# A change to a kernel

A Trainium2 kernel in raw Bass. Each change is traced through the code before it is run; then its result is given, and at the end why.

## The inputs

From the reference program:

~~~python
D_MODEL = 1024
BATCH = 1
SEQ = 256
DEPTH = 1
FOURIER_GROUPS = 4
FOURIER_GROUP_DIM = 128
D_FOURIER = FOURIER_GROUPS * FOURIER_GROUP_DIM
D_CONV = D_MODEL
CONV_WIDTH = 3
N_BRANCHES = 2
D_IN_PROJ = D_FOURIER + 3 * D_CONV + N_BRANCHES * D_MODEL
N_EXPERTS = 16
EC_CAPACITY = 2
D_EXPERT = 2048
N_MOD = 6
RMS_EPS = 1e-6
PLE_DIM = 256
HEAD_DIM = 64
DIFF_HEADS = 4
DIFF_QK = 2 * HEAD_DIM
DIFF_V = 2 * HEAD_DIM
DIFF_WIDTH = DIFF_HEADS * DIFF_V
DIL_HEADS = 8
DIL_WIDTH = DIL_HEADS * HEAD_DIM
DIL_PATTERNS = ((128, 1), (512, 4), (2048, 16))
MIX_WIDTH = DIFF_WIDTH + DIL_WIDTH
Q_BLOCK = 128
NORM_EPS = 1e-6
MASK_VALUE = -1e30
IN_SPLIT_SIZES = (
    DIFF_HEADS * DIFF_QK,
    DIFF_HEADS * DIFF_QK,
    DIFF_WIDTH,
    DIL_WIDTH,
    DIL_WIDTH,
    DIL_WIDTH,
    MIX_WIDTH,
)
IN_WIDTH = sum(IN_SPLIT_SIZES)
IN_SPLIT_IDX = tuple(int(v) for v in np.cumsum(IN_SPLIT_SIZES)[:-1])
_drawn_inputs = setup_inputs
def setup_inputs(seed=0):
    out = dict(first_inputs(seed))
    for name, value in second_inputs(seed + 1).items():
        if name != "x":
            out[name + "_2"] = value
    return out
def setup_inputs(seed=0):
    import zlib
    import numpy as np
    out = dict(_drawn_inputs(seed))
    spreads = {}
    factors = {'b_ada': 2.724,
     'g_norm_mix': 6.513,
     'b_gate': 8.0,
     'g_norm_moe': 8.0,
     'b_router': 8.0,
     'g_final': 2.761,
     'mix_norm_g_2': 4.783,
     'diff_q_norm_g_2': 8.0,
     'diff_k_norm_g_2': 8.0,
     'lambda_q1_2': 4.313,
     'lambda_k1_2': 3.138,
     'lambda_k2_2': 2.794,
     'diff_sub_norm_g_2': 8.0,
     'dil_q_norm_g_2': 8.0,
     'dil_k_norm_g_2': 8.0,
     'ple_norm_g_2': 8.0}
    for name, (base, spread) in spreads.items():
        noise = np.random.default_rng([zlib.crc32(name.encode()), seed]).standard_normal(out[name].shape)
        drawn = base * np.exp(spread * noise) if base else spread * noise
        out[name] = __import__('jax').numpy.asarray(drawn.astype(out[name].dtype))
    for name, factor in factors.items():
        out[name] = (out[name] * factor).astype(out[name].dtype)
    return out
~~~

## The kernel

This version passes the check below. Parts that the changes do not touch are left out, as marked.

~~~python
from contextlib import ExitStack
import numpy as np
import concourse.bass as bass
from concourse import mybir
F32 = mybir.dt.float32
F32R = mybir.dt.float32r
ALU = mybir.AluOpType
ACT = mybir.ActivationFunctionType
AX = mybir.AxisListType
P = 128
SEQ, D = 256, 1024
TT = SEQ // P
KD = D // P
BANK = 512
DF = 512
FG = DF // P
NE, CAP, DE = 16, 32, 2048
SLOT = 2048
RING = 16
# ... lines 20 to 22 left out
DH = 64
# ... lines 24 to 26 left out
HEAD_SLOTS = ADA0 + WIN + ADA1 + ADA2 + WF + WCO + WO
EXPERT_SLOTS = 24
HEAD_PARTS, HEAD_RING = 4, RING - 4
TAIL_ROOM, TAIL_PARTS = 8, 3
TAIL_RING = RING - TAIL_ROOM - TAIL_PARTS
FIRST_TAIL = HEAD_SLOTS + NE * EXPERT_SLOTS
# ... lines 33 to 41 left out
    before = (g[:, None] < g[None, :]).astype(np.float32)
# ... lines 43 to 58 left out
TAIL_UNITS = [("q_diff", 2), ("k_diff", 2), ("q_dil", 2), ("turn_q_diff", 0), ("turn_k_diff", 0), ("k_dil", 2),
# ... lines 60 to 71 left out
def build(nc, t, out):
    ctx = ExitStack()
    with ctx:
        def sem(name):
            return ctx.enter_context(nc.semaphore(name))
        BASE = 16512
        ring = nc.alloc_sbuf_tensor_at("ring", [P, RING, SLOT], F32, offset=BASE)
        ring_r = [nc.alloc_sbuf_tensor_at(f"ring_r{p}", [P, SLOT], F32R, offset=BASE + p * SLOT * 4) for p in range(RING)]
# ... lines 80 to 83 left out
        def own(n):
            at = top[0]
            top[0] += -(-n // 8) * 8
            return arena[:, at:at + n]
        def shaped(ap, **dims):
            names = list(dims)
            return ap.rearrange(f"p ({' '.join(names)}) -> p {' '.join(names)}", **dims)
        x = shaped(own(TT * D), t=TT, d=D)
        xr_at = top[0]
        xr_flat = own(TT * D)
        xr = shaped(xr_flat, t=TT, d=D)
        ht_at = top[0]
        ht_flat = own(TT * D)
        ht = shaped(ht_flat, k=KD, s=SEQ)
        small = own(P + P + CAP)
        ident, before, slot_no = small[:, 0:P], small[:, P:2 * P], small[:, 2 * P:2 * P + CAP]
# ... lines 100 to 106 left out
        stat = shaped(own(5 * 4 * TT), n=5, c=4, t=TT)
        half_sum = shaped(own(8), i=2, n=2, t=TT)
        lam_in = shaped(own(4 * DH), v=4, d=DH)
        lam_s = own(8)
# ... lines 111 to 113 left out
        cat_flat = own(2 * D)
        gm_row, gf_row = cat_flat[:, 0:D], cat_flat[:, D:2 * D]
        cat = shaped(cat_flat, t=TT, d=D)
        gfin = own(D)
        stage = top[0]
# ... lines 119 to 126 stand in the diff
        dftg = area(256, 256)
        vt = shaped(area(512, 1024), k=4, s=SEQ)
        cv = shaped(area(1536, 4 * 258), k=4, s=258)
        conv = shaped(area(2568, 1024), k=4, s=SEQ)
        st_hi, st_lo = parts("st_hi", stage + 3592, KD), parts("st_lo", xr_at, KD)
        norm_tmp = shaped(area(3592, 2048), k=KD, s=SEQ)
        ga = shaped(area(5640, 2048), k=KD, s=SEQ)
# ... lines 134 to 147 left out
        act_h = area(5888, BANK)
        act_t = shaped(area(6400, BANK), c=4, m=P)
        y = shaped(area(6912, 2 * BANK), n=2, c=BANK)
        wr = shaped(area(9736, P), k=KD, e=NE)
        br = area(8064, NE)
        logit = shaped(area(8080, 32), t=TT, e=NE)
        prob = shaped(area(8112, 32), t=TT, e=NE)
        sel = shaped(area(8144, 32), t=TT, e=NE)
        slot_of = shaped(area(8176, 32), t=TT, e=NE)
        route = shaped(area(8208, 8), c=4, t=TT)
        prob_t = area(8216, SEQ)
# ... lines 159 to 169 stand in the diff
        kt = [shaped(spare[:, 10240 + 1024 * i:11264 + 1024 * i], k=4, s=SEQ) for i in range(2)]
        v = shaped(spare[:, 12288:14336], t=TT, d=D)
        szt = shaped(spare[:, 14336:16384], k=KD, s=SEQ)
        s0_flat, wt_flat = area(0, 2048), area(2048, 2048)
# ... lines 174 to 180 left out
        pt = shaped(area(8192, 512), c=2, s=SEQ)
        gt = shaped(s0_flat, t=TT, d=D)
        def bank(b, **dims):
            return shaped(psum[:, b, :], **dims) if dims else psum[:, b, :]
        x_loaded, tables_loaded, vec_loaded, lam_loaded = (sem(n) for n in ("x_loaded", "tables_loaded", "vec_loaded", "lam_loaded"))
        gain_loaded, gain_turned, gain_ready = sem("gain_loaded"), sem("gain_turned"), sem("gain_ready")
        dft_loaded, side_loaded, bias_loaded = (sem(n) for n in ("dft_loaded", "side_loaded", "bias_loaded"))
        router_loaded, gate_bias_loaded = sem("router_loaded"), sem("gate_bias_loaded")
# ... lines 189 to 195 stand in the diff
        gate_row_done, gate_row_ready = sem("gate_row_done"), sem("gate_row_ready")
        squared, mean_ready, root_ready, xr_ready = (sem(n) for n in ("squared", "mean_ready", "root_ready", "xr_ready"))
        norm_turned, norm_act, norm_dve = sem("norm_turned"), sem("norm_act"), sem("norm_dve")
# ... lines 199 to 204 stand in the diff
        dve_chain, act_chain, pool_chain = sem("dve_chain"), sem("act_chain"), sem("pool_chain")
        logits_done, exp_ready, prob_ready, prob_turned = (sem(n) for n in ("logits_done", "exp_ready", "prob_ready", "prob_turned"))
        soft_in = sem("soft_in")
        mask_ready, mask_turned, sel_ready, slots_done, pick_ready = (sem(n) for n in ("mask_ready", "mask_turned", "sel_ready", "slots_done", "pick_ready"))
        gathered, xet_act, xet_dve = sem("gathered"), sem("xet_act"), sem("xet_dve")
        cur_ready, gw_turned, gwt_ready = sem("cur_ready"), sem("gw_turned"), sem("gwt_ready")
        sig_ready, gated, act_ready, act_turned, act_t_ready = (sem(n) for n in ("sig_ready", "gated", "act_ready", "act_turned", "act_t_ready"))
        y_act, y_dve, scattered = sem("y_act"), sem("y_dve"), sem("scattered")
        pt_turned, pt_ready = sem("pt_turned"), sem("pt_ready")
        lam_sums, lam_exps, lam_ready = sem("lam_sums"), sem("lam_exps"), sem("lam_ready")
        qk_squared, qk_mean, qk_root, qn_ready = (sem(n) for n in ("qk_squared", "qk_mean", "qk_root", "qn_ready"))
        scores_done, scores_read, max_ready, exps_done, w_ready = (sem(n) for n in ("scores_done", "scores_read", "max_ready", "exps_done", "w_ready"))
        sgz_ready, cat_ready, yt_ready = sem("sgz_ready"), sem("cat_ready"), sem("yt_ready")
        yt_hi_ready = sem("yt_hi_ready")
        gate_sig, out_ready, stored = sem("gate_sig"), sem("out_ready"), sem("stored")
# ... lines 220 to 226 left out
        first_slot = {f"ada0_{k}": k for k in range(KD)}
# ... lines 228 to 252 left out
        def place(s):
            if s < HEAD_SLOTS:
                return head_position(s), s // HEAD_RING + 1
            e = s - HEAD_SLOTS
            if s < FIRST_TAIL:
                return e % RING, head_loads(e % RING) + e // RING + 1
            n = s - FIRST_TAIL
            p = RING - TAIL_RING + n % TAIL_RING
            return p, head_loads(p) + NE * EXPERT_SLOTS // RING + n // TAIL_RING + 1
# ... lines 262 to 272 left out
        tail_split = list(range(FIRST_TAIL + 1, FIRST_TAIL + len(tail_stream)))
        split_no = {s: n for n, s in enumerate(head_split + tail_split)}
        part_place = {s: HEAD_RING + n % HEAD_PARTS for n, s in enumerate(head_split)}
# ... lines 276 to 278 left out
        def split_slots(units, after):
            seen, plan = 0, {}
            todo = [list(range(first_slot[name], first_slot[name] + n)) if n else [] for name, n in units] + [after]
            for u in range(len(units)):
                upto = next(n for n in range(u + 1, len(todo)) if todo[n])
                plan[u] = [s for n in range(max(seen, u) + 1, upto + 1) for s in todo[n]] if upto > seen else []
                seen = max(seen, upto)
            return plan
# ... lines 287 to 306 left out
            for j in range(2):
                eng.wait_ge(sems[2 * (u % 2) + j], u // 2 + 2)
        def gate_bank(c, tt):
            return (4 + c if c < 2 else c - 2) + 2 * tt
# ... lines 311 to 317 stand in the diff
            for s, src in enumerate(head_stream):
                if s == X_AFTER:
                    sp.dma_start(x, t["x"][0].rearrange("(t p) d -> p t d", p=P)).then_inc(x_loaded, 16)
                if s == 2:
# ... lines 322 to 324 left out
                sp.dma_start(slot_in(s, k=src.shape[1], n=src.shape[2]), src).then_inc(loaded[place(s)[0]], 16)
            with sp.Fori(0, NE // 2) as i:
                for h in range(2):
                    for j in range(EXPERT_SLOTS):
# ... lines 329 to 337 left out
                        sp.dma_start(slot_in(s, k=src.shape[1], n=src.shape[2]), src).then_inc(loaded[place(s)[0]], 16)
            for n, src in enumerate(tail_stream):
                s = FIRST_TAIL + n
                sp.wait_ge(slot_used, FIRST_TAIL - TAIL_RING + n + 1 if n < TAIL_RING else s - TAIL_RING + 1)
                sp.dma_start(slot_in(s, k=src.shape[1], n=src.shape[2]), src).then_inc(loaded[place(s)[0]], 16)
# ... lines 343 to 348 left out
        def _(pool):
# ... lines 350 to 352 left out
            for row, name in enumerate(("diff_q_norm_g_2", "diff_k_norm_g_2", "dil_q_norm_g_2", "dil_k_norm_g_2")):
                for half in range(2):
                    pool.dma_start(vec2[row:row + 1, half * DH:(half + 1) * DH], t[name]).then_inc(gain_loaded, 16)
            pool.dma_start(vec2[4:5, :], t["diff_sub_norm_g_2"]).then_inc(gain_loaded, 16)
            for n, name in enumerate(("lambda_q1_2", "lambda_k1_2", "lambda_q2_2", "lambda_k2_2")):
                pool.dma_start(lam_in[:, n, :], t[name][0].partition_broadcast(P)).then_inc(lam_loaded, 16)
# ... lines 359 to 362 left out
            with nc.allow_non_contiguous_dma(reason="64 B rows of the small router"):
# ... lines 364 to 366 left out
            await_bank(pool, "head", head_u["ya1"], 1)
            for row, q in ((gm_row, Q_GATE_M), (gf_row, Q_GATE_F)):
                pool.dma_start(row, t["b_ada"][0, q * P:q * P + D].partition_broadcast(P)).then_inc(gate_bias_loaded, 16)
# ... lines 370 to 375 stand in the diff
                    src = weigh_flat[:, tt, bass.ds(e * CAP, CAP)].unsqueeze(1).broadcast_to([P, 4, CAP])
                    nc.gpsimd.tensor_copy(gw_cur[h][:, tt], src).then_inc(cur_ready, 1)
            pool.wait_ge(xet_act, 4)
            pool.wait_ge(xet_dve, 4)
            pool.wait_ge(pick_ready, 4)
            take(0, 0)
            take(1, 1)
            with pool.Fori(0, NE // 2 - 1) as i:
                for h in range(2):
                    pool.wait_ge(slot_used, 2 * EXPERT_SLOTS * i + (HEAD_SLOTS + h * EXPERT_SLOTS + 16))
# ... lines 386 to 394 stand in the diff
            def end_first(ins):
                ins.then_inc(first_ready, 1)
            def end_second(ins, slots):
# ... lines 398 to 400 left out
                    ins.then_inc(second_ready, 1)
            def split_product(to, left, right, start, stop):
                mm(to, left[0], right[0], start=start, stop=False)
# ... lines 404 to 410 stand in the diff
                    w = split_slot(s + j, k=KD, n=HALF)
                    for c in range(2):
                        for k in range(KD):
# ... lines 414 to 435 left out
            def turn_norm(n, first_bank):
                turns = turned_norms.index(n)
                pe.wait_ge(xr_ready, 2 * turns + 2)
# ... lines 439 to 471 left out
            for u, (name, slots) in enumerate(HEAD_UNITS):
# ... lines 473 to 501 left out
                elif name in ("ya0", "ya1"):
                    await_read(pe, free, head_u["group"])
                    w = split_slot(first_slot[name], k=FG, n=BANK)
                    for j in range(2):
                        for c in range(2):
                            at = slice((2 * j + c) * P, (2 * j + c + 1) * P)
# ... lines 508 to 549 left out
            mm(psum[:, 3, 0:NE], before, sel[:, 0, :], start=True, stop=True)
            mm(psum[:, 3, NE:2 * NE], ones, sel[:, 0, :], start=True, stop=False)
            mm(psum[:, 3, NE:2 * NE], before, sel[:, 1, :], start=False, stop=True).then_inc(slots_done, 1)
            pe.wait_ge(pick_ready, 2)
            pe.wait_ge(rows_ready, 2)
            for k in range(KD):
# ... lines 556 to 565 stand in the diff
                for h in range(2):
                    def slot_wait(j):
                        s = HEAD_SLOTS + h * EXPERT_SLOTS + j
                        p, n = place(s)
# ... lines 570 to 719 left out
        def _(act):
            f = nc.scalar.activation
            count = [0]
            def link(ins):
                count[0] += 1
                ins.then_inc(act_chain, 1)
                act.wait_ge(act_chain, count[0])
# ... lines 727 to 739 left out
            def split_ahead(slots):
                for s in slots:
                    arrived(act, s)
                    if s in part_before:
                        act.wait_ge(slot_used, part_before[s] + 1)
                    f(ring_r[part_place[s]][:], ring[:, place(s)[0], :], ACT.Copy).then_inc(hi_ready, 1)
# ... lines 746 to 773 left out
            for q in range(4):
                act.wait_ge(norm_spread, q + 1)
                f(ht_hi[:, 2 * q:2 * q + 2, :], norm_tmp[:, 2 * q:2 * q + 2, :], ACT.Copy).then_inc(norm_hi, 1)
            split_ahead([first_slot["fourier_in"] + 1])
            for u, (name, _) in enumerate(HEAD_UNITS):
# ... lines 779 to 783 left out
                if name == "fourier_in":
                    await_bank(act, "head", u, 0)
                    f(u_rows[:, 0, :], bank(b), ACT.Copy).then_inc(free[b], 1)
                elif name in ("v0", "v1"):
                    await_bank(act, "head", u, 0)
                    f(vt[:, 0:2, :], bank(b, c=2, s=SEQ), ACT.Copy).then_inc(free[b], 1)
                elif name in ("seq01", "seq23"):
                    await_bank(act, "head", u, 0)
                    f(ab[:, 2 * (name == "seq23"), :], bank(b), ACT.Copy).then_inc(free[b], 1)
                elif name == "group":
                    for j in range(2):
                        await_bank(act, "head", u, j)
                        f(fm_hi[:, 2 * j:2 * j + 2, :], bank(b + j, c=2, s=SEQ), ACT.Copy).then_inc(fm_hi_ready, 1)
                elif name in ("b0", "b1"):
                    for j in range(2):
                        k = 4 * int(name[1]) + 2 * j
                        act.wait_ge(free[b + j], u // 2 + 2)
                        f(st_hi[:, k:k + 2, :], conv[:, 2 * j:2 * j + 2, :], ACT.Copy).then_inc(st_hi_ready, 1)
                elif name in ("yb0", "yb1"):
                    for j in range(2):
                        k = 4 * int(name[2]) + 2 * j
                        act.wait_ge(free[b + j], u // 2 + 2)
                        f(ht_hi[:, k:k + 2, :], ga[:, k:k + 2, :], ACT.Copy).then_inc(z_hi_ready, 1)
                elif name[:2] in ("ga", "gb"):
# ... lines 808 to 811 left out
                    for j in range(2):
                        await_bank(act, "head", u, j)
                        for c in range(2):
                            k = 4 * int(name[2]) + 2 * j + c
                            at = C_BGATE + (0 if name[:2] == "ga" else KD) + k
                            gate = ga[:, k, :] if name[:2] == "ga" else gb[k // 4][:, k % 4, :]
                            ins = f(gate, bank(b + j, c=2, s=SEQ)[:, c, :], ACT.Sigmoid, bias=col[:, at:at + 1])
                        ins.then_inc(free[b + j], 1)
            split_ahead([first_slot["w_o"] + 2, first_slot["w_o"] + 3])
            for n in range(2):
                for tt in range(TT):
                    act.wait_ge(x_ready, 2 * n + tt + 1)
# ... lines 824 to 829 stand in the diff
            f(lam_s[:, 2:4], lam_s[:, 0:2], ACT.Exp).then_inc(lam_exps, 1)
            for k in range(0, KD, 2):
                act.wait_ge(gathered, k + 1)
                f(xet[:, k, :], bank(4 + k % 4), ACT.Identity, scale=mod_a[:, KD + k:KD + k + 1],
                  bias=mod_t[:, Q_SHIFT_F + k:Q_SHIFT_F + k + 1]).then_inc(xet_act, 1)
            with act.Fori(0, NE // 2) as i:
                for h in range(2):
                    act.wait_ge(gw_turned, 2 * i + (h + 1))
                    f(gwt, bank(2, t=4, m=P)[:, 0:TT, :], ACT.Copy).then_inc(gwt_ready, 1)
# ... lines 839 to 841 left out
                    f(act_t, bank(0, c=4, m=P), ACT.Copy).then_inc(act_t_ready, 1)
                    act.wait_ge(slot_used, 2 * EXPERT_SLOTS * i + (HEAD_SLOTS + (h + 1) * EXPERT_SLOTS))
                    f(y[:, 0, :], bank(2), ACT.Copy).then_inc(y_act, 1)
            act.wait_ge(pt_turned, 1)
            f(pt, bank(3, c=2, s=SEQ), ACT.Copy).then_inc(pt_ready, 1)
# ... lines 847 to 849 left out
            for b in (0, 2):
                act.wait_ge(slot_used, first_slot["w_pp"] + 1)
                f(pp[:, b // 2, 0:BANK], bank(b), ACT.Copy).then_inc(tfree[b], 1)
            squares(3, lambda tt: act.wait_ge(x_ready, 8 + tt + 1))
            roots(3)
            split_ahead([first_slot["q_diff"] + 1])
            split_norm(2, 4, col[:, C_MIX2:C_MIX2 + KD])
            def exponentials(a):
                act.wait_ge(max_ready, a + 1)
                s = scores[a % 2]
                for hh in range(8):
                    ins = f(s[:, hh, :], s[:, hh, :], ACT.Exp, bias=soft[:, a, 0, hh:hh + 1], accum_out=soft[:, a, 1, hh:hh + 1])
# ... lines 862 to 868 stand in the diff
                        await_bank(act, "tail", u, tt)
                        if i:
                            act.wait_ge(qk_mean, i)
                        f(sqt[:, tt, :], bank(b + tt), ACT.Square).then_inc(qk_squared, 1)
                        f(qn[i][:, tt, :], bank(b + tt), ACT.Copy).then_inc(tfree[b + tt], 1)
# ... lines 874 to 883 left out
                elif name.startswith("turn_k"):
                    i = int(name == "turn_k_dil")
                    await_bank(act, "tail", u, 0)
                    f(kt[i][:, 0:2, :], bank(b, c=2, s=SEQ), ACT.Copy, scale=gain[:, 2 * i + 1:2 * i + 2]).then_inc(tfree[b], 1)
                elif name in ("v_diff", "v_dil"):
                    at = 512 * (name == "v_dil")
                    await_bank(act, "tail", u, 0)
                    f(v[:, 0, at:at + 512], bank(b), ACT.Copy).then_inc(tfree[b], 1)
                elif name in ("z0", "z1"):
                    n = int(name[1])
                    if n:
                        await_read(act, tfree, tail_u["z0"])
# ... lines 896 to 898 left out
                elif name.startswith(("turn_w", "turn_e")):
                    i = {"turn_w0": 0, "turn_w1": 8, "turn_e0a": 0, "turn_e0b": 8, "turn_e1a": 0, "turn_e1b": 8}[name]
                    await_bank(act, "tail", u, 0)
                    f(wt[:, i:i + 4, :], bank(b, i=4, m=P), ACT.Copy).then_inc(tfree[b], 1)
                elif name == "pv_diff":
                    for tt in range(TT):
                        await_bank(act, "tail", u, tt)
                        f(sqt[:, tt, :], bank(b + tt), ACT.Square).then_inc(qk_squared, 1)
                        f(cat[:, tt, 0:512], bank(b + tt), ACT.Copy).then_inc(tfree[b + tt], 1)
                    act.wait_ge(qk_mean, 5)
                    f(head_stat[:, 2, 0:8], head_stat[:, 1, 0:8], ACT.Sqrt).then_inc(qk_root, 1)
                elif name.startswith("turn_cat"):
                    for j in range(2):
# ... lines 912 to 917 stand in the diff
            for tt in range(TT):
                for n in range(2):
                    act.wait_ge(x_ready, 10 + 2 * tt + n + 1)
# ... lines 921 to 923 left out
            split_ahead([first_slot["w_gate"] + 2, first_slot["w_gate"] + 3])
# ... lines 925 to 929 left out
        def _(dve):
            count = [0]
            V = nc.vector
            def link(ins):
                count[0] += 1
                ins.then_inc(dve_chain, 1)
                dve.wait_ge(dve_chain, count[0])
            sums_before = [0, 2, 6, 8, 10]
            def norm_rows(n, halves=None):
# ... lines 939 to 941 left out
                V.tensor_scalar(stat[:, n, 1, :], stat[:, n, 0, :], 1.0 / D, EPS, ALU.mult, ALU.add).then_inc(mean_ready, 1)
                dve.wait_ge(root_ready, n + 1)
                link(V.reciprocal(stat[:, n, 3, :], stat[:, n, 2, :]))
            def norm_diagonal(n):
                for tt in range(TT):
                    V.tensor_scalar(diag_r[:, tt, :], ident, stat[:, n, 3, tt:tt + 1], None, ALU.mult).then_inc(xr_ready, 1)
            def spread_norm(n, first_bank, scale, shift, sems=None):
                for q in (1, 3):
                    dve.wait_ge(norm_turned, 4 * n + q + 1)
                    for c in range(2):
                        k = 2 * q + c
                        src = bank(first_bank + q, c=2, s=SEQ)[:, c, :]
                        if shift is None:
                            ins = V.tensor_scalar(ht[:, k, :], src, scale[:, k:k + 1], None, ALU.mult)
                        else:
                            ins = V.tensor_scalar(ht[:, k, :], src, scale[:, k:k + 1], shift[:, k:k + 1], ALU.mult, ALU.add)
# ... lines 958 to 963 stand in the diff
            def rest(to, whole, hi, ready):
                V.tensor_tensor(to, whole, hi.bitcast(F32), ALU.subtract).then_inc(ready, 1)
            def split_norm(first_bank, scale, at):
                for q in range(4):
                    dve.wait_ge(norm_hi, at + q + 1)
                    for c in range(2):
                        k = 2 * q + c
                        ins = V.scalar_tensor_tensor(ht_lo[:, k, :], bank(first_bank + q, c=2, s=SEQ)[:, c, :], scale[:, k:k + 1],
                                                     ht_hi[:, k, :].bitcast(F32), ALU.mult, ALU.subtract)
                    ins.then_inc(norm_lo, 1)
            def modulation_columns(b, from_bank):
                dve.wait_ge(mod_turned, b + 1)
                src = bank(from_bank, c=4, g=4, r=32)[:, :, :, 0].rearrange("p c g -> p g c")
                at = slice(16 * b, 16 * b + 16)
                link(V.tensor_tensor(shaped(mod_t[:, at], g=4, c=4), src, shaped(col[:, C_BADA + 16 * b:C_BADA + 16 * b + 16], g=4, c=4), ALU.add))
# ... lines 979 to 982 left out
            link(V.tensor_tensor(c_act, col[:, C_C:C_C + KD], sig_c, ALU.mult))
            V.tensor_copy(c_rep, c_act.unsqueeze(2).broadcast_to([P, KD, 32])).then_inc(c_ready, 1)
            dve.wait_ge(x_loaded, 16)
# ... lines 986 to 995 stand in the diff
            V.tensor_scalar(sub_gain, gain[:, 4:5], 1.0 - LAM_INIT, None, ALU.mult)
            modulation_columns(0, 5)
            V.scalar_tensor_tensor(mod_a[:, 0:KD], mod_t[:, Q_SCALE_M:Q_SCALE_M + KD], 1.0, col[:, C_GMIX:C_GMIX + KD],
                                   ALU.add, ALU.mult).then_inc(mod_ready, 1)
# ... lines 1000 to 1012 left out
            for u, (name, _) in enumerate(HEAD_UNITS):
# ... lines 1014 to 1028 left out
                elif name in ("c0", "c1"):
# ... lines 1030 to 1036 left out
                    for tap in range(3):
                        for c in range(4):
# ... lines 1039 to 1042 left out
                            else:
                                ins = V.scalar_tensor_tensor(conv[:, c, :], src, col[:, w:w + 1], conv[:, c, :], ALU.mult, ALU.add)
# ... lines 1045 to 1060 left out
                elif name in ("yb0", "yb1"):
                    await_read(dve, free, head_u["gb" + name[2]])
                    await_read(dve, free, head_u["ya" + name[2]])
                    for j in range(2):
# ... lines 1065 to 1068 left out
                        V.tensor_tensor(ga[:, k:k + 2, :], ga[:, k:k + 2, :], gate, ALU.add).then_inc(free[b + j], 1)
# ... lines 1070 to 1072 left out
                        rest(ht_lo[:, k:k + 2, :], ga[:, k:k + 2, :], ht_hi[:, k:k + 2, :], z_ready)
                    if name == "yb0":
                        modulation_columns(1, 6)
                        modulation_columns(2, 7)
# ... lines 1077 to 1082 stand in the diff
                    dve.wait_ge(gate_row_done, 2 * g + n + 1)
                    cols = slice(n * BANK, (n + 1) * BANK)
                    V.tensor_tensor(row[:, cols], bank(4 + 2 * g + n), row[:, cols], ALU.add).then_inc(gate_row_ready, 1)
            dve.wait_ge(gate_row_ready, 2)
            for n in range(2):
                dve.wait_ge(slot_used, first_slot["w_o"] + 2 * n + 2)
                for tt in range(TT):
                    b = 2 * tt + n
                    cols = slice(n * BANK, (n + 1) * BANK)
# ... lines 1092 to 1095 left out
                    V.tensor_tensor(x[:, tt, cols], x[:, tt, cols], mix_tmp[:, tt, :], ALU.add).then_inc(x_ready, 1)
            dve.wait_ge(x_ready, 4)
            norm_rows(1, halves=0)
# ... lines 1099 to 1106 stand in the diff
            link(V.tensor_reduce(route[:, 0, :], logit, AX.X, ALU.max))
            V.tensor_tensor(logit, logit, route[:, 0, :].unsqueeze(2).broadcast_to([P, TT, NE]), ALU.subtract).then_inc(soft_in, 1)
            dve.wait_ge(exp_ready, 1)
            link(V.tensor_reduce(route[:, 1, :], prob, AX.X, ALU.add))
            link(V.reciprocal(route[:, 2, :], route[:, 1, :]))
            V.tensor_tensor(prob, prob, route[:, 2, :].unsqueeze(2).broadcast_to([P, TT, NE]), ALU.mult).then_inc(prob_ready, 1)
# ... lines 1113 to 1117 left out
            V.tensor_scalar(left_t[0:NE, :], left_t[0:NE, :], 0.0, None, ALU.is_lt).then_inc(mask_ready, 1)
# ... lines 1119 to 1122 left out
            link(V.scalar_tensor_tensor(slot_of, sel, -UNPICKED, bank(3)[:, 0:32].rearrange("p (t e) -> p t e", t=TT), ALU.mult, ALU.add))
            for tt in range(TT):
                V.tensor_tensor(pick[:, tt], slot_of[:, tt, :].unsqueeze(2).broadcast_to([P, NE, CAP]),
                                slot_no.unsqueeze(1).broadcast_to([P, NE, CAP]), ALU.is_equal).then_inc(pick_ready, 1)
# ... lines 1127 to 1134 stand in the diff
                                ALU.mult, ALU.add).then_inc(xet_dve, 1)
            with dve.Fori(0, NE // 2) as i:
                for h in range(2):
# ... lines 1138 to 1141 left out
                    V.tensor_tensor(act_h, bank(1), sig_a, ALU.mult).then_inc(act_ready, 1)
                    dve.wait_ge(slot_used, 2 * EXPERT_SLOTS * i + (HEAD_SLOTS + (h + 1) * EXPERT_SLOTS))
                    V.tensor_copy(y[:, 1, :], bank(3)).then_inc(y_dve, 1)
            dve.wait_ge(scattered, NE)
            dve.wait_ge(gate_row_ready, 4)
            for tt in range(TT):
                for n in range(2):
                    cols = slice(n * BANK, (n + 1) * BANK)
                    link(V.tensor_tensor(y[:, n, :], bank(4 + 2 * tt + n), gf_row[:, cols], ALU.mult))
                    V.tensor_tensor(x[:, tt, cols], x[:, tt, cols], y[:, n, :], ALU.add).then_inc(x_ready, 1)
            dve.wait_ge(x_ready, 8)
            norm_rows(2)
            for tt in range(TT):
                V.scalar_tensor_tensor(x[:, tt, :], x[:, tt, :], stat[:, 2, 3, tt:tt + 1], gfin, ALU.mult, ALU.mult).then_inc(x_ready, 1)
            split_ahead([first_slot["q_diff"]])
            for b in (1, 3):
                dve.wait_ge(slot_used, first_slot["w_pp"] + 1)
                V.tensor_copy(pp[:, b // 2, BANK:2 * BANK], bank(b)).then_inc(tfree[b], 1)
# ... lines 1160 to 1167 left out
            def head_roots(n, width, heads, target):
# ... lines 1169 to 1173 left out
                V.tensor_scalar(head_stat[:, 1, 0:nh], head_stat[:, 0, 0:nh], 1.0 / width, EPS, ALU.mult, ALU.add).then_inc(qk_mean, 1)
                dve.wait_ge(qk_root, n + 1)
                link(V.reciprocal(head_stat[:, 3, 0:nh], head_stat[:, 2, 0:nh]))
                for tt in range(TT):
                    rows = target(tt).rearrange("p (h e) -> p h e", h=heads)
                    r = head_stat[:, 3, tt * heads:(tt + 1) * heads].unsqueeze(2).broadcast_to([P, heads, width])
                    V.tensor_tensor(rows, rows, r, ALU.mult).then_inc(qn_ready if n < 4 else cat_ready, 1)
            def score_max(a):
                s = scores[a % 2]
                dve.wait_ge(bias_loaded, 16)
                for j in range(4):
# ... lines 1185 to 1189 left out
                    V.scalar_tensor_tensor(s[:, 2 * j:2 * j + 2, :], bank(4 + j, c=2, s=SEQ), SCALE, pos, ALU.mult, ALU.add).then_inc(scores_read, 1)
                dve.wait_ge(scores_read, 4 * a + 4)
                V.tensor_reduce(soft[:, a, 0, :], s, AX.X, ALU.max, negate=True).then_inc(max_ready, 1)
            def diff_weights(a):
# ... lines 1194 to 1196 left out
                link(V.tensor_scalar(soft[:, a, 3, :], soft[:, a, 2, :], lam_s[:, 5:6], None, ALU.mult))
                for hh in range(4):
                    ins = V.tensor_scalar(s[:, 2 * hh, :], s[:, 2 * hh, :], soft[:, a, 2, 2 * hh:2 * hh + 1], None, ALU.mult)
                link(ins)
                for hh in range(4):
                    ins = V.scalar_tensor_tensor(s[:, 2 * hh, :], s[:, 2 * hh + 1, :], soft[:, a, 3, 2 * hh + 1:2 * hh + 2], s[:, 2 * hh, :],
                                                 ALU.mult, ALU.add)
# ... lines 1204 to 1210 stand in the diff
                    head_roots(i, DH, 8, lambda tt: qn[i][:, tt, :])
                elif name.startswith("turn_q"):
                    i = int(name == "turn_q_dil")
                    dve.wait_ge(memset_done, 7)
                    await_bank(dve, "tail", u, 1)
                    for c in range(2):
                        r = slice(c * DH, (c + 1) * DH)
# ... lines 1218 to 1223 left out
                elif name in ("v_diff", "v_dil"):
                    at = 512 * (name == "v_dil")
                    await_bank(dve, "tail", u, 1)
                    V.tensor_copy(v[:, 1, at:at + 512], bank(b + 1)).then_inc(tfree[b + 1], 1)
# ... lines 1228 to 1249 left out
                elif name.startswith("turn_cat"):
                    i = int(name[-1])
                    await_read(dve, tfree, tail_u[f"z{i}"])
                    for j in range(2):
                        await_bank(dve, "tail", u, j)
                        k = 4 * i + 2 * j
                        if i == 0:
                            ins = V.scalar_tensor_tensor(szt[:, k:k + 2, :], bank(b + j, c=2, s=SEQ), sub_gain, szt[:, k:k + 2, :], ALU.mult, ALU.mult)
                        else:
                            ins = V.tensor_tensor(szt[:, k:k + 2, :], bank(b + j, c=2, s=SEQ), szt[:, k:k + 2, :], ALU.mult)
                        ins.then_inc(tfree[b + j], 1)
                    for j in range(2):
# ... lines 1262 to 1267 stand in the diff
                    diff_weights(("k_dil", "v_dil").index(name))
            split_ahead([first_slot["w_out"] + 3, first_slot["w_gate"], first_slot["w_gate"] + 1])
            dve.wait_ge(slot_used, first_slot["w_out"] + 4)
            for tt in range(TT):
                for n in range(2):
                    cols = slice(n * BANK, (n + 1) * BANK)
                    V.tensor_tensor(x[:, tt, cols], x[:, tt, cols], bank(4 + 2 * tt + n), ALU.add).then_inc(x_ready, 1)
# ... lines 1275 to 1279 left out
            for c in range(4):
                cols = slice(c * HALF, (c + 1) * HALF)
                for tt in range(TT):
                    dve.wait_ge(gate_sig, 2 * c + tt + 1)
                    link(V.tensor_tensor(gt[:, tt, cols], gt[:, tt, cols], pp[:, tt, cols], ALU.mult))
                    V.tensor_tensor(x[:, tt, cols], x[:, tt, cols], gt[:, tt, cols], ALU.add).then_inc(out_ready, 1)
def vec_sources(t):
    found = [(C_C, t["c"].rearrange("b (k p) -> (b k) p", p=P))]
    for at, name in ((C_GMIX, "g_norm_mix"), (C_GMOE, "g_norm_moe"), (C_MIX2, "mix_norm_g_2"), (C_PLE, "ple_norm_g_2"),
                     (C_BADA, "b_ada"), (C_BGATE, "b_gate")):
# ... lines 1290 to 1310 left out
~~~

## The check

Each version is built for the chip and then run in the instruction-level simulator with its race detector on. The run must end, and the outputs must be finite and agree with the reference within bounds. A version can fail by a data race, a semaphore race, a deadlock, NaN or inf, wrong values, a read of memory that it has not written, or a refusal by the build. The simulator fills memory that was never written with NaN and refuses most reads of bytes that still belong to an earlier tile. The race detector takes semaphore waits and drains, with what follows from them, as order. Queue order serves between TensorE's matmuls and transposes, except in the row-tile case below; on another engine it does not order a compute instruction's write after an earlier compute instruction's read, whatever the distance. It also counts as data races, when nothing orders them, two engines on one PSUM bank and 32-partition quadrant, reads included; two matmuls from different row tiles of one tiling mode into one bank and quadrant; and two Pool instructions in which different Q7 cores both read or both write the same 16 partitions, the cores being counted from each operand's start partition. A wait on an engine's compute instruction covers its earlier compute instructions. Most reads of SBUF or PSUM bytes last written under another tensor's name are refused, padding included.

## Change 1, to the kernel above

~~~diff
--- before.py
+++ after.py
@@ -119,8 +119,10 @@
         def area(at, n):
             assert stage + at + n <= SIZE, stage + at + n - SIZE
             return arena[:, stage + at:stage + at + n]
+        def arena_at(at):
+            return BASE + (RING * SLOT + at) * 4
         def parts(name, at, k):
-            a = nc.alloc_sbuf_tensor_at(name, [P, k * SEQ], F32R, offset=BASE + (RING * SLOT + at) * 4)
+            a = nc.alloc_sbuf_tensor_at(name, [P, k * SEQ], F32R, offset=arena_at(at))
             return shaped(a[:], k=k, s=SEQ)
         ht_hi, ht_lo = parts("ht_hi", ht_at, KD), parts("ht_lo", stage + 7688, KD)
         c_rep = shaped(area(0, 256), k=KD, r=32)
@@ -159,11 +161,15 @@
         left_t = area(8472, SEQ)
         top8 = area(8728, 8)
         p_rows = shaped(area(8736, 512), t=TT, c=SEQ)
-        zero = act_h
-        pick = shaped(ht_flat[:, 0:1024], t=TT, e=NE, s=CAP)
+        rows_hi = shaped(nc.alloc_sbuf_tensor_at("rows_hi", [P, TT * D], F32R, offset=arena_at(xr_at))[:], t=TT, d=D)
+        rows_lo = shaped(nc.alloc_sbuf_tensor_at("rows_lo", [P, TT * D], F32R, offset=arena_at(stage + 5120))[:], t=TT, d=D)
+        rows_tmp = shaped(area(5120, TT * D), t=TT, d=D)
+        pick_r = nc.alloc_sbuf_tensor_at("pick_r", [P, TT * NE * CAP], F32R, offset=arena_at(ht_at))[:]
+        zero = nc.alloc_sbuf_tensor_at("zero", [P, BANK], mybir.dt.bfloat16, offset=arena_at(stage + 7424))[:]
+        pick = shaped(pick_r, t=TT, e=NE, s=CAP)
         weigh = shaped(ht_flat[:, 1024:2048], t=TT, e=NE, s=CAP)
         weigh_flat = shaped(ht_flat[:, 1024:2048], t=TT, n=NE * CAP)
-        pick_flat = shaped(ht_flat[:, 0:1024], t=TT, n=NE * CAP)
+        pick_flat = shaped(pick_r, t=TT, n=NE * CAP)
         spare = ring[:, 0:TAIL_ROOM, :].rearrange("p a b -> p (a b)")
         bias = shaped(spare[:, 0:6144], t=TT, h=12, s=SEQ)
         qz = [shaped(spare[:, 6144 + 2048 * i:8192 + 2048 * i], k=4, c=2, s=SEQ) for i in range(2)]
@@ -189,7 +195,7 @@
         loaded = [sem(f"slot{p}_loaded") for p in range(RING)]
         slot_used = sem("slot_used")
         memset_done = sem("memset_done")
-        hi_ready, lo_ready = sem("hi_ready"), sem("lo_ready")
+        hi_ready, lo_ready, lo_pool_ready = sem("hi_ready"), sem("lo_ready"), sem("lo_pool_ready")
         vec_turned, vec_ready = sem("vec_turned"), sem("vec_ready")
         sig_c_ready, c_ready = sem("sig_c_ready"), sem("c_ready")
         mod_rows_ready, mod_turned, mod_ready = sem("mod_rows_ready"), sem("mod_turned"), sem("mod_ready")
@@ -199,6 +205,7 @@
         norm_spread, norm_hi, norm_lo = sem("norm_spread"), sem("norm_hi"), sem("norm_lo")
         fm_hi_ready, st_hi_ready, st_ready, z_hi_ready, z_ready = (sem(n) for n in ("fm_hi_ready", "st_hi_ready", "st_ready", "z_hi_ready", "z_ready"))
         x_ready, rows_ready = sem("x_ready"), sem("rows_ready")
+        rows_hi_ready, zero_ready = sem("rows_hi_ready"), sem("zero_ready")
         first_ready, second_ready = sem("first_ready"), sem("second_ready")
         free = [sem(f"head_bank{b}_read") for b in range(4)]
         tfree = [sem(f"tail_bank{b}_read") for b in range(4)]
@@ -311,7 +318,9 @@
         head_u = {name: u for u, (name, _) in enumerate(HEAD_UNITS)}
         tail_u = {name: u for u, (name, _) in enumerate(TAIL_UNITS)}
         head_ahead = split_slots(HEAD_UNITS, [first_slot["w_o"], first_slot["w_o"] + 1])
-        tail_ahead = split_slots(TAIL_UNITS, [first_slot["w_out"] + i for i in range(3)])
+        tail_ahead = split_slots(TAIL_UNITS[:tail_u["z1"] + 1], [first_slot["w_out"]])
+        ahead_late = {"z1": tail_ahead.pop(tail_u["z1"]), "turn_e0b": [first_slot["w_out"] + 1], "turn_cat0": [first_slot["w_out"] + 2]}
+        pool_split = [s for s in tail_split if (s - FIRST_TAIL) % 2 == 0]
         block = ctx.enter_context(nc.Block())
         @block.sync
         def _(sp):
@@ -370,6 +379,14 @@
             pool.wait_ge(slot_used, first_slot["w_o"] + WO)
             pool.dma_start(br, t["b_router"][0].partition_broadcast(P)).then_inc(router_loaded, 16)
             pool.dma_start(p_rows, t["p_2"][0, 0].rearrange("(t p) c -> p t c", p=P)).then_inc(side_loaded, 16)
+            pool.wait_ge(xr_ready, 4)
+            for tt in range(TT):
+                nc.gpsimd.tensor_scalar(rows_tmp[:, tt, :], x[:, tt, :], stat[:, 1, 3, tt:tt + 1], None, ALU.mult).then_inc(pool_chain, 1)
+            for tt in range(TT):
+                pool.wait_ge(rows_hi_ready, tt + 1)
+                pool.wait_ge(pool_chain, tt + 1)
+                nc.gpsimd.tensor_tensor(rows_lo[:, tt, :], rows_tmp[:, tt, :], rows_hi[:, tt, :].bitcast(F32), ALU.subtract).then_inc(rows_ready, 1)
+            nc.gpsimd.memset(zero, 0.0).then_inc(zero_ready, 1)
             def take(e, h):
                 nc.gpsimd.tensor_copy(cur[h], xet[:, :, bass.ds(e * CAP, CAP)]).then_inc(cur_ready, 1)
                 for tt in range(TT):
@@ -386,9 +403,14 @@
                     take(2 * i + (2 + h), h)
             pool.wait_ge(slot_used, FIRST_TAIL)
             pool.dma_start(bias, t["bias"].rearrange("(t p) h s -> p t h s", p=P)).then_inc(bias_loaded, 16)
-            for i in range(2):
-                nc.gpsimd.memset(qz[i][DH:P, :, 0, :], 0.0).then_inc(memset_done, 1)
-                nc.gpsimd.memset(qz[i][0:DH, :, 1, :], 0.0).then_inc(memset_done, 1)
+            for s in pool_split:
+                pool.wait_ge(hi_ready, split_no[s] + 1)
+                nc.gpsimd.tensor_tensor(ring_r[place(s)[0]][:], ring[:, place(s)[0], :], ring_r[part_place[s]][:].bitcast(F32),
+                                        ALU.subtract).then_inc(lo_pool_ready, 1)
+                if s == pool_split[0]:
+                    for i in range(2):
+                        nc.gpsimd.memset(qz[i][DH:P, :, 0, :], 0.0).then_inc(memset_done, 1)
+                        nc.gpsimd.memset(qz[i][0:DH, :, 1, :], 0.0).then_inc(memset_done, 1)
         @block.tensor
         def _(pe):
             mm = nc.tensor.matmul
@@ -404,7 +426,10 @@
                 mm(to, left[0], right[1], start=False, stop=False)
                 return mm(to, left[1], right[0], start=False, stop=stop)
             def split_slot(s, **dims):
-                pe.wait_ge(lo_ready, split_no[s] + 1)
+                if s in pool_split:
+                    pe.wait_ge(lo_pool_ready, pool_split.index(s) + 1)
+                else:
+                    pe.wait_ge(lo_ready, len([n for n in split_no if n <= s and n not in pool_split]))
                 return [shaped(ring_r[p][:], **dims) for p in (part_place[s], place(s)[0])]
             def transposed_product(s, u, act_parts):
                 for j in range(2):
@@ -556,10 +581,13 @@
                 if k >= 4:
                     pe.wait_ge(xet_act if k % 2 == 0 else xet_dve, (k - 4) // 2 + 1)
                 for tt in range(TT):
-                    last = mm(bank(4 + k % 4), xr[:, tt, k * P:(k + 1) * P], pick_flat[:, tt, :], start=(tt == 0), stop=(tt == 1))
+                    for n, rows in enumerate((rows_hi, rows_lo)):
+                        last = mm(bank(4 + k % 4), rows[:, tt, k * P:(k + 1) * P], pick_flat[:, tt, :],
+                                  start=(tt == 0 and n == 0), stop=(tt == 1 and n == 1))
                 last.then_inc(gathered, 1)
             pe.wait_ge(xet_act, 4)
             pe.wait_ge(xet_dve, 4)
+            pe.wait_ge(zero_ready, 1)
             for b in range(4):
                 mm(bank(4 + b), zero[:, 0:P], zero, start=True, stop=True)
             with pe.Fori(0, NE // 2) as i:
@@ -824,6 +852,8 @@
                     half_squares(0, n, tt)
             roots(1)
             spread_norm(1, 4, mod_a[:, KD:2 * KD], mod_t[:, Q_SHIFT_F:])
+            for tt in range(TT):
+                f(rows_hi[:, tt, :], x[:, tt, :], ACT.Copy, scale=stat[:, 1, 3, tt:tt + 1]).then_inc(rows_hi_ready, 1)
             act.wait_ge(soft_in, 1)
             f(prob, logit, ACT.Exp).then_inc(exp_ready, 1)
             act.wait_ge(lam_sums, 2)
@@ -862,7 +892,7 @@
                 ins.then_inc(exps_done, 1)
             for u, (name, _) in enumerate(TAIL_UNITS):
                 b = 2 * (u % 2)
-                split_ahead(tail_ahead[u])
+                split_ahead(tail_ahead.get(u, ()))
                 if name in ("q_diff", "k_diff", "q_dil", "k_dil"):
                     i = ("q_diff", "k_diff", "q_dil", "k_dil").index(name)
                     for tt in range(TT):
@@ -912,6 +942,7 @@
                         k = 4 * int(name[-1]) + 2 * j
                         act.wait_ge(tfree[b + j], u // 2 + 2)
                         f(ht_hi[:, k:k + 2, :], szt[:, k:k + 2, :], ACT.Copy).then_inc(yt_hi_ready, 1)
+                split_ahead(ahead_late.get(name, ()))
                 if name in SCORES_AFTER:
                     exponentials(SCORES_AFTER[name])
             split_ahead([first_slot["w_out"] + 3, first_slot["w_gate"], first_slot["w_gate"] + 1])
@@ -958,6 +989,8 @@
                     ins.then_inc(sems[q] if sems else norm_dve, 1)
             def split_ahead(slots):
                 for s in slots:
+                    if s in pool_split:
+                        continue
                     dve.wait_ge(hi_ready, split_no[s] + 1)
                     V.tensor_tensor(ring_r[place(s)[0]][:], ring[:, place(s)[0], :], ring_r[part_place[s]][:].bitcast(F32),
                                     ALU.subtract).then_inc(lo_ready, 1)
@@ -986,10 +1019,6 @@
             norm_rows(0)
             for tt in range(TT):
                 V.tensor_scalar(xr[:, tt, :], x[:, tt, :], stat[:, 0, 3, tt:tt + 1], None, ALU.mult).then_inc(xr_ready, 1)
-            dve.wait_ge(lam_loaded, 64)
-            for n in range(2):
-                link(V.tensor_tensor(lam_in[:, 2 * n, :], lam_in[:, 2 * n, :], lam_in[:, 2 * n + 1, :], ALU.mult))
-                V.tensor_reduce(lam_s[:, n:n + 1], lam_in[:, 2 * n, :], AX.X, ALU.add).then_inc(lam_sums, 1)
             dve.wait_ge(gain_turned, 1)
             V.tensor_copy(gain[:, 0:5], psum[:, 6, 0:5]).then_inc(gain_ready, 1)
             dve.wait_ge(gain_ready, 1)
@@ -1077,6 +1106,10 @@
                         V.scalar_tensor_tensor(mod_a[:, KD:2 * KD], mod_t[:, Q_SCALE_F:Q_SCALE_F + KD], 1.0, col[:, C_GMOE:C_GMOE + KD],
                                                ALU.add, ALU.mult).then_inc(mod_ready, 1)
             split_ahead([first_slot["w_o"] + 2, first_slot["w_o"] + 3])
+            dve.wait_ge(lam_loaded, 64)
+            for n in range(2):
+                link(V.tensor_tensor(lam_in[:, 2 * n, :], lam_in[:, 2 * n, :], lam_in[:, 2 * n + 1, :], ALU.mult))
+                V.tensor_reduce(lam_s[:, n:n + 1], lam_in[:, 2 * n, :], AX.X, ALU.add).then_inc(lam_sums, 1)
             dve.wait_ge(gate_bias_loaded, 32)
             for g, row in ((0, gm_row), (1, gf_row)):
                 for n in range(2):
@@ -1099,8 +1132,6 @@
             norm_diagonal(1)
             dve.wait_ge(mod_ready, 2)
             spread_norm(1, 4, mod_a[:, KD:2 * KD], mod_t[:, Q_SHIFT_F:])
-            for tt in range(TT):
-                V.tensor_scalar(xr[:, tt, :], x[:, tt, :], stat[:, 1, 3, tt:tt + 1], None, ALU.mult).then_inc(rows_ready, 1)
             dve.wait_ge(logits_done, 1)
             dve.wait_ge(router_loaded, 32)
             link(V.tensor_tensor(logit, bank(0)[:, 0:32].rearrange("p (t e) -> p t e", t=TT), br.unsqueeze(1).broadcast_to([P, TT, NE]), ALU.add))
@@ -1127,8 +1158,7 @@
             dve.wait_ge(prob_ready, 1)
             dve.wait_ge(pick_ready, 2)
             for tt in range(TT):
-                V.tensor_tensor(weigh[:, tt], pick[:, tt], prob[:, tt, :].unsqueeze(2).broadcast_to([P, NE, CAP]), ALU.mult).then_inc(pick_ready, 1)
-            V.memset(zero, 0.0).then_inc(pick_ready, 1)
+                V.tensor_tensor(weigh[:, tt], pick[:, tt].bitcast(F32), prob[:, tt, :].unsqueeze(2).broadcast_to([P, NE, CAP]), ALU.mult).then_inc(pick_ready, 1)
             for k in range(1, KD, 2):
                 dve.wait_ge(gathered, k + 1)
                 V.tensor_scalar(xet[:, k, :], bank(4 + k % 4), mod_a[:, KD + k:KD + k + 1], mod_t[:, Q_SHIFT_F + k:Q_SHIFT_F + k + 1],
@@ -1204,7 +1234,7 @@
                 ins.then_inc(w_ready, 1)
             for u, (name, _) in enumerate(TAIL_UNITS):
                 b = 2 * (u % 2)
-                split_ahead(tail_ahead[u])
+                split_ahead(tail_ahead.get(u, ()))
                 if name in ("q_diff", "k_diff", "q_dil", "k_dil"):
                     i = ("q_diff", "k_diff", "q_dil", "k_dil").index(name)
                     await_read(dve, tfree, u)
@@ -1262,6 +1292,7 @@
                         k = 4 * i + 2 * j
                         dve.wait_ge(yt_hi_ready, k // 2 + 1)
                         rest(ht_lo[:, k:k + 2, :], szt[:, k:k + 2, :], ht_hi[:, k:k + 2, :], yt_ready)
+                split_ahead(ahead_late.get(name, ()))
                 if name in SCORES_AFTER:
                     score_max(SCORES_AFTER[name])
                 if name in ("k_dil", "v_dil"):
~~~

### Trace

1. The diff, hunk by hunk.
- `arena_at`: address helper, same arithmetic as before.
- New tensors: `rows_hi` (F32R, at `xr_at`), `rows_lo` (F32R, stage+5120), `rows_tmp` (arena name, same bytes as `rows_lo`), `pick_r` (F32R, at `ht_at`), `zero` (bf16, stage+7424).
- New semaphores `lo_pool_ready`, `rows_hi_ready`, `zero_ready`.
- `tail_ahead` cut at `z1`; `ahead_late`; `pool_split` (even tail slots).
- Pool writes `rows_tmp`, `rows_lo`, `zero`.
- Pool splits the even tail slots; the `qz` memsets move into that loop.
- PE `split_slot` waits on two counters.
- Gather matmuls read `rows_hi`, `rows_lo`, `pick_flat`; PE waits on `zero_ready`.
- ACT writes `rows_hi`.
- ACT and DVE use `tail_ahead.get` and `ahead_late`; DVE skips pool slots.
- The lambda block moves later on DVE.
- DVE's `xr` write and `zero` memset are removed; `weigh` reads `pick` by bitcast.

2. Pool's reads of `x` and `stat`. `pool.wait_ge(xr_ready, 4)`: increments 1-2 come from the norm-0 `xr` writes, 3-4 from `norm_diagonal(1)`. That follows `dve.wait_ge(x_ready, 4)` and the linked reciprocal into `stat[:, 1, 3, :]`. Both inputs are final when Pool starts.

3. ACT's write of `rows_hi`. It reads `stat[:, 1, 3]` after ACT's `spread_norm(1, 4, ...)`. The DVE twin waits on `norm_turned`, which PE gives after `pe.wait_ge(xr_ready, 2 * turns + 2)`. The ACT body of `spread_norm` is left out. The destination bytes held `st_lo` earlier (`parts("st_lo", xr_at, KD)`), read by PE before the `w_o` products that `x_ready` 4 follows. No printed line after the gather reads `xr` under the arena name.

4. The in-place low part. For tt=0 Pool waits `rows_hi_ready>=1` and `pool_chain>=1`; for tt=1 both at 2. Each `tensor_tensor` reads `rows_tmp[:, tt]` under the arena name that wrote it, then writes the same bytes as `rows_lo`. tt=0 covers 5120..6144, tt=1 covers 6144..7168, so tt=1's read is not renamed by tt=0's write. Every operand starts at partition 0, so each Q7 core keeps its own 16 partitions. `pool_chain` shows no other printed increment. `rows_ready` still reaches 2, now from Pool, and `pe.wait_ge(rows_ready, 2)` covers `rows_hi` through Pool's waits.

5. What else lives at stage+5120..7168? Head tensors `st_hi` (3592..5640) and `ga` (5640..7688) are dead once `slot_used` passes `w_o + WO`, which Pool awaits, and `xr_ready` 4 covers DVE. Expert tensors `act_h` (5888..6400), `act_t` (6400..6912) and `y` (6912..7936) are written in the expert loop, after PE has finished the gather. The range 5120..5888 belongs to lines 134-147, left out, where `xet`, `cur`, `sig_a` and `mix_tmp` are placed. `xet[:, 0]` is written at `gathered>=1` while PE still reads `rows_lo` for k=1..7, so an overlap would matter; its offset is not printed.

6. `zero`. 512 bf16 values are 1024 bytes, 256 words: 7424..7680. That is clear of `rows_lo` (ends 7168) and of `ht_lo` (starts 7688). It overlaps `y[:, 1, :]` (7424..7936). DVE writes `y[:, 1, :]` only after `slot_used` of expert 0, a PE increment after the zero matmuls. The Pool memset follows `xr_ready` 4, so `ga` readers are covered. PE waits `zero_ready>=1`. bf16 times bf16 into an fp32 bank of 512 columns is legal.

7. `pick_ready` lost one increment. Before: 2 pick, 2 weigh, 1 memset. Now the maximum is 4. Printed waits are `pe.wait_ge(pick_ready, 2)`, `dve.wait_ge(pick_ready, 2)`, `pool.wait_ge(pick_ready, 4)`; all reachable. The zero hunk removes no wait for 5, and PE was covered earlier through `xet_dve` 4. The count holds.

8. `pick_r`. DVE writes `pick[:, tt]` with `is_equal`, values 0 and 1, exact. PE and the `weigh` product read under `pick_r`. `weigh` stays in `ht_flat[:, 1024:2048]`, words disjoint from 0..1024. The gather gives four matmuls per k into `bank(4 + k % 4)`, 512 columns, `start` only on tt=0, n=0: one group per bank, sum hi+lo.

9. Tail split counts. `tail_split` begins at FIRST_TAIL+1, so `pool_split` holds +2, +4, ... and DVE keeps +1, +3, .... DVE's first tail call `split_ahead([first_slot["q_diff"]])` takes +1 if `q_diff` opens the split list; ACT's `q_diff + 1` is +2, Pool's first. PE's `lo_ready` target counts non-pool slots up to s, right as long as DVE splits in ascending order. Order of the late calls: `z1` gives `w_out`, `turn_e0b` gives `w_out+1`, `turn_cat0` gives `w_out+2`, then `w_out+3`, `w_gate`, `w_gate+1`. `hi_ready` follows the same ascending order on ACT provided the unit list runs z1, turn_e0b, turn_cat0; that list is left out. `tail_ahead.pop(tail_u["z1"])`: for u=z1-1 the next non-empty entry is z1, for u=z1 it is `after`, giving `[w_out]`.

10. Cycle through Pool? Pool waits only on `hi_ready`. ACT waits in `split_ahead` on `arrived` and `slot_used >= part_before+1`. TAIL_PARTS is 3: the part for `w_out` was used three slots back, before z1's two slots, already consumed. `w_out+1` and `w_out+2` reuse z1's parts, which PE consumes in z1, earlier than `turn_e0b`. `w_out+3` waits for PE's use of `w_out`, after the loop as before. No cycle forms. A part is rewritten by ACT after PE's `slot_used`, which follows `lo_pool_ready`, so Pool's read of the part is ordered; the ring reload is ordered by the same counter. Pool's read of `ring` follows `hi_ready`, hence `arrived`.

11. The `qz` memsets. They run after the first pool slot; `dve.wait_ge(memset_done, 7)` sits in `turn_q`, several units later, and the count is unchanged. `qz` lies in ring rows 3-4, the tail ring and parts in rows 8-15: disjoint from Pool's neighbouring `tensor_tensor`. The memsets starting at partition 64 write partitions 64-127 of ring bytes. Counted from the start partition, their cores differ from those of the `tensor_tensor` for partitions 64-127. The check counts two Pool instructions in which different cores both write the same 16 partitions. The memset at `qz[i][DH:P]` and the write of `ring_r[...]` over all 128 partitions fit that wording, with no wait between them; so did the passing pair? No: `[DH:P]` and `[0:DH]` share no partition, and i=0 and i=1 use equal starts. The new neighbour is therefore a fresh case, unless the rule needs common bytes, which these lack.

12. The lambda block. It increments `lam_sums` later, still before ACT's `act.wait_ge(lam_sums, 2)` after the router softmax; it waits only on a DMA. Closed.

13. Pool writing F32R outputs. DVE and ACT already do; for GpSimd compute the Trainium skill does not say, so no refusal follows from the printed lines.

14. Weighing. Counts, names and waits close in steps 2-10. The open items are the memset beside the Pool split (step 11), the unprinted layout under `rows_lo` (step 5) and F32R on Pool (step 13). A data race is two accesses to the same memory, and in step 11 the bytes are disjoint, in different ring rows, so it ranks as possible only. The riskiest new access is the in-place `rows_lo` write, closed by `pool.wait_ge(pool_chain, tt + 1)` and `pe.wait_ge(rows_ready, 2)`. The forecast is a pass.

Verdict before the run: it passes the check (chance of passing: 57 in 100).

### Result

The version failed with a data race.

~~~text
RaceCondition: Serialization hazard (Pool instruction with Q7 core 4 writing SBUF partitions 64-79 then Pool instruction with Q7 core 0 writing SBUF partitions 64-79): the earlier instruction is Pool instruction #84 and engine Pool is only synchronized with Pool instructions through #82 when the current instruction issues; two Q7 cores both reading, or both writing, the same 16 SBUF partitions at the same time can corrupt data and hang the Pool engine (seen on trn2 hardware). Make the Pool engine wait for the earlier instruction's completion before it issues the current one.
Earlier instruction:
I-622 :  PL TensorTensor wait:S[hi_ready]>=34 out=[dt.float32r@ring_r13_63_set:[[2048, 128], [1, 2048]]] in=[dt.float32@ring_49_set+26624:[[32768, 128], [1, 2048]], dt.float32@ring_r9_59_set:[[2048, 128], [1, 2048]]] op=AluOpType.subtract  update:S[lo_pool_ready]++1
Current instruction:
I-623 :  PL Memset out=[dt.float32@ring_49_set+2103296:[[32768, 64], [512, 4], [1, 256]]] mode=Const constant=0  update:S[memset_done]++1
~~~

## Trying a fix

Step 11 describes this pair: I-622 is the first Pool split, over 128 partitions (core 4 on 64-79), and I-623 the `qz[0][DH:P]` memset (core 0). Disjoint bytes do not excuse it. Waits are needed before the memsets and, for the next split, after them.

~~~diff
--- before.py
+++ after.py
@@ -409,7 +409,9 @@
                                         ALU.subtract).then_inc(lo_pool_ready, 1)
                 if s == pool_split[0]:
+                    pool.wait_ge(lo_pool_ready, 1)
                     for i in range(2):
                         nc.gpsimd.memset(qz[i][DH:P, :, 0, :], 0.0).then_inc(memset_done, 1)
                         nc.gpsimd.memset(qz[i][0:DH, :, 1, :], 0.0).then_inc(memset_done, 1)
+                    pool.wait_ge(memset_done, 7)
         @block.tensor
         def _(pe):
~~~

`lo_pool_ready` 1 comes from the split itself, so the memsets start after its completion. `memset_done` 7 orders the next split after all four memsets, likely with three increments from left-out lines; `turn_q` already relies on that total. Both waits count Pool's own earlier work, so no cycle is expected. The memsets agree on cores among themselves. The remaining risk is a later fault in the tail, such as the order of the late splits, that this stop hid. Chance of passing: 85 in 100.

The patched version passed the check.

The pass confirms that the two waits together clear the report; neither was run alone, and the patched version was not run on a chip. The patch cures the fault and keeps the change, giving up overlap between the memsets and the subtractions on each side. Only four `memset_done` increments are printed and the wait for 7 was met, so at least three come from left-out lines. That there are exactly three, so that 7 covers all four memsets, is a guess, and the engine that makes them is not printed. The last memset, `qz[1][0:DH]`, starts at partition 0 like the subtractions, so it needs no wait itself.

## Why change 1 failed

The deciding rule comes from the check: Pool instructions in which different Q7 cores both write the same 16 partitions need a wait or an explicit drain between them, with each core counted from the operand's start partition. Common bytes are not required.

In the passing kernel, `pool.wait_ge(slot_used, FIRST_TAIL)` and a DMA issue stood between the expert loop's last Pool copies and the memsets, and no compute instruction is printed after them. Change 1 put a subtraction over all 128 partitions directly before the first memset, which starts at partition 64, and further subtractions after the last.

The Trainium skill, GPSIMD Engine Reference, agrees that consecutive Pool instructions are no barrier.

The trace in hindsight. Step 11 said the two writes "fit that wording, with no wait between them", then left an exit: "unless the rule needs common bytes, which these lack". Step 14 took that exit unchecked: "the bytes are disjoint, in different ring rows, so it ranks as possible only". The check's wording lists the Q7 case as one it "also counts", on "the same 16 partitions", with no mention of bytes, so the race outranked the pass. Step 11 also looked only at the neighbour before the memsets; the subtraction for the next slot follows them waiting only on `hi_ready`. The other open items, the layout under `rows_lo` (step 5) and F32R on Pool (step 13), stand unchanged in the patched version, which passed the check.

To carry over. When a Pool compute instruction is moved or added beside another, compare the start partitions of their operands: if both write, or both read, shared partitions from starts that give them to different cores, the check needs the later one ordered after the earlier one's completion, by a wait on it, through other waits or by an explicit drain, even where the bytes are disjoint. Look at the neighbours on both sides of the moved or added instruction.
